# A change to a kernel

A Trainium2 kernel in raw Bass. Each change is traced through the code before it is run; then its result is given, and at the end why.

## The inputs

From the reference program:

~~~python
D_MODEL = 2048
BATCH = 1
SEQ = 256
DEPTH = 1
CHUNK = 64
Q_BLOCK = 128
ATTN_WIDTH = D_MODEL // 2
SSM_WIDTH = D_MODEL - ATTN_WIDTH
N_HEADS = 8
HEAD_DIM = ATTN_WIDTH // (2 * N_HEADS)
V_DIM = 2 * HEAD_DIM
ROT_DIM = HEAD_DIM // 4
ROPE_THETA = 500000.0
SSM_GROUP = 16
N_SSM_GROUPS = SSM_WIDTH // SSM_GROUP
SSM_STATE = 64
D_FF = 256 * ((8 * D_MODEL // 3 + 255) // 256)
IN_COLS = 3 * ATTN_WIDTH + SSM_WIDTH
N_MOD = 9
EPS = 1e-6
NEG_INF = -1e30
kernel_name = "hymba_diffattn_s5_macaron_block"
~~~

The reference program's inputs, by name, type and shape:

~~~text
x: float32 [1, 256, 2048]
c: float32 [1, 2048]
positions: int32 [1, 256]
w_ada: float32 [1, 2048, 18432]
b_ada: float32 [1, 18432]
ffn1_norm: float32 [1, 2048]
ffn1_w1: float32 [1, 2048, 5632]
ffn1_w3: float32 [1, 2048, 5632]
ffn1_w2: float32 [1, 5632, 2048]
mix_norm: float32 [1, 2048]
w_in: float32 [1, 2048, 4096]
q_norm: float32 [1, 64]
k_norm: float32 [1, 64]
lambda_q1: float32 [1, 64]
lambda_k1: float32 [1, 64]
lambda_q2: float32 [1, 64]
lambda_k2: float32 [1, 64]
attn_subln: float32 [1, 128]
ssm_a_re: float32 [1, 64, 64]
ssm_a_im: float32 [1, 64, 64]
ssm_log_dt: float32 [1, 64]
ssm_b_re: float32 [1, 64, 64, 16]
ssm_b_im: float32 [1, 64, 64, 16]
ssm_c_re: float32 [1, 64, 16, 64]
ssm_c_im: float32 [1, 64, 16, 64]
ssm_d: float32 [1, 64, 16]
w_glu: float32 [1, 1024, 1024]
b_glu: float32 [1, 1024]
ssm_out_norm: float32 [1, 1024]
w_out: float32 [1, 2048, 2048]
ffn2_norm: float32 [1, 2048]
ffn2_w1: float32 [1, 2048, 5632]
ffn2_w3: float32 [1, 2048, 5632]
ffn2_w2: float32 [1, 5632, 2048]
~~~

## The kernel

This version passes the check below. Parts that the changes do not touch are left out, as marked.

~~~python
from contextlib import ExitStack
import numpy as np
import concourse.bass as bass
from concourse import mybir
F32 = mybir.dt.float32
F32R = mybir.dt.float32r
I32 = mybir.dt.int32
ACT = mybir.ActivationFunctionType
ALU = mybir.AluOpType
AX = mybir.AxisListType
P = 128
D = 2048
T = 256
TT = T // P
KD = D // P
NB = 512
F = 5632
THIRDS = (4, 4, 3)
AW = 1024
SW = 1024
HEADS = 8
HD = 64
ROT = 16
GROUPS = 64
GC = 16
ST = 64
# ... lines 27 to 32 stand in the diff
TWO_PI = 2.0 * np.pi
C1 = 6.28125
C2 = float(np.float32(np.floor((TWO_PI - C1) * 2 ** 21) / 2 ** 21))
C3 = float(np.float32(TWO_PI - C1 - C2))
INV_FREQ = [float(v) for v in (np.float32(500000.0) ** (-np.arange(0, 16, 2, dtype=np.float32) / np.float32(16)))]
SIN_SCALE = float(np.nextafter(np.float32(TWO_PI), np.float32(0)))
FFN_QUADS = sum(8 * n + 4 * n for n in THIRDS)
Q_FFN1 = 0
Q_WIN = FFN_QUADS
Q_GLU = Q_WIN + 32
Q_OUT = Q_GLU + 4
Q_FFN2 = Q_OUT + 16
FFN_PAIRS = sum(n + 2 for n in THIRDS)
J_FFN1 = 0
J_WIN = FFN_PAIRS
J_GLU = J_WIN + 4
J_OUT = J_GLU + 1
J_FFN2 = J_OUT + 4
T_H1 = 0
T_FFN1 = 8
T_H2 = T_FFN1 + 2 * sum(THIRDS)
T_U = T_H2 + 8
# ... lines 55 to 60 left out
T_AO = T_A2 + 2 * HEADS - A_FIRST
T_H3 = T_AO + 4
T_FFN2 = T_H3 + 8
FIRST_STEP = 10
XA_OUT = 24
XA_FFN2 = XA_OUT + 16
# ... lines 67 to 74 left out
def build(nc, x, c, positions, w_ada, b_ada, ffn1_norm, ffn1_w1, ffn1_w3, ffn1_w2,
# ... lines 76 to 80 left out
    with ctx:
        def sb(name, shape, dt=F32):
            return ctx.enter_context(nc.sbuf_tensor(name, [P] + shape, dt))
        def overlay(first, *specs):
            with ExitStack() as s:
                if first:
                    s.enter_context(nc.sbuf_tensor(f"skip_{specs[0][0]}", [P, first // 4], F32))
# ... lines 88 to 90 left out
        X = sb("X", [TT, D])
        raw = sb("raw", [4, 4, NB])
# ... lines 93 to 107 left out
        cond = sb("cond", [KD])
# ... lines 109 to 127 left out
        gt_hi, gt_lo, s1, g, ada, acc, gate = overlay(
            0, ("gt_hi", [16, T], F32R), ("gt_lo", [16, T], F32R), ("s1", [TT, NB], F32),
            ("g", [TT, NB], F32), ("ada", [2, 4, NB], F32), ("acc", [2, 2, NB], F32), ("gate", [D], F32))
        (xs,) = overlay(0, ("xs", [TT, D], F32))
# ... lines 132 to 170 left out
        raw_landed = [sem(f"raw_landed{i}") for i in range(4)]
        ada_landed = [sem(f"ada_landed{i}") for i in range(2)]
# ... lines 173 to 176 left out
        ada_fma = sem("ada_fma")
# ... lines 178 to 185 left out
        x_added = sem("x_added")
# ... lines 187 to 197 left out
        xs_ready = sem("xs_ready")
# ... lines 199 to 246 left out
        ada_v, w1a, w3a, w2a = wv(w_ada), wv(ffn1_w1), wv(ffn1_w3), wv(ffn1_w2)
# ... lines 248 to 252 left out
        def cols512(v, k, n):
            return v[:, 4 * k:4 * k + 4, bass.ds(n * NB, NB)]
        def thirds(q0, j0, t0):
            blk = 0
            for n in THIRDS:
                yield blk, n, q0, q0 + 8 * n, j0, t0
                blk, q0, j0, t0 = blk + n, q0 + 12 * n, j0 + n + 2, t0 + 2 * n
        def looped(eng, n, body):
            body(0)
# ... lines 262 to 285 stand in the diff
            return small[:, 96 + 8 * (i % 2):104 + 8 * (i % 2)]
        def tile_steps(s):
            if s < FIRST_STEP:
                return []
            return range((s - FIRST_STEP) * NT // (32 - FIRST_STEP), (s + 1 - FIRST_STEP) * NT // (32 - FIRST_STEP))
        block = ctx.enter_context(nc.Block())
        @block.sync
        def _(sp):
# ... lines 294 to 304 stand in the diff
            col(ssm_a_re[0].rearrange("(r g) p -> r (g p)", g=2), 0, 32, 0)
            col(ssm_a_im[0].rearrange("(r g) p -> r (g p)", g=2), 32, 32, 0)
            sp.dma_start(small[64:96, 24:26], ssm_log_dt[0].rearrange("(r g) -> r g", g=2)).then_inc(small_in, 16)
            col(ffn1_norm.rearrange("a (k p) -> (a k) p", p=P), 16, 16, 1)
            col(mix_norm.rearrange("a (k p) -> (a k) p", p=P), 32, 16, 1)
            col(ffn2_norm.rearrange("a (k p) -> (a k) p", p=P), 48, 16, 1)
# ... lines 311 to 314 left out
            col(ba[128:144], 0, 16, 3)
            for dst, src in ((bnat_re, ssm_b_re), (bnat_im, ssm_b_im)):
                bv = src[0].rearrange("(r g) p c -> (g p) r c", g=2)
                sp.dma_start(dst[:], bv).then_inc(small_in, 16)
            for dst, src in ((cnat_re, ssm_c_re), (cnat_im, ssm_c_im)):
                cv = src[0].rearrange("(j g) c p -> (g c) j p", g=8)
# ... lines 321 to 349 stand in the diff
                if s == 4:
                    sp.wait_ge(tr_free, T_H2 + 8)
                    sp.dma_start(dskip[:], ssm_d.rearrange("a g c -> a (g c)").to_broadcast([P, SW]))\
                        .then_inc(mix_in, 16)
                    sp.dma_start(qkn[:, 0], q_norm.to_broadcast([P, HD])).then_inc(mix2_in, 16)
                    sp.dma_start(qkn[:, 1], k_norm.to_broadcast([P, HD])).then_inc(mix2_in, 16)
                    sp.wait_ge(gain_ones, 1)
                    for w, gain in enumerate((q_norm, k_norm)):
                        for p0 in (ROT, HD + ROT):
                            sp.dma_start(gain_col[p0:p0 + HD - ROT, w:w + 1],
                                         gain[:, ROT:HD].rearrange("a d -> d a")).then_inc(mix2_in, 16)
                    for i, v in enumerate((lambda_q1, lambda_k1, lambda_q2, lambda_k2)):
                        sp.dma_start(lamv[:, i], v.to_broadcast([P, HD])).then_inc(mix2_in, 16)
                    sp.dma_start(posi[:], positions.rearrange("a (t p) -> p (a t)", p=P),
                                 allow_slow_non_contiguous=True).then_inc(mix2_in, 16)
                    sp.dma_start(posr[:], positions.to_broadcast([P, T])).then_inc(mix2_in, 16)
            for s in range(4):
                load_quad(Q_GLU + s, 0, cols512(glu_v, s % 2, s // 2))
            sp.wait_ge(ysum_ready, 2)
            sp.dma_start(bglu_b[:], b_glu.to_broadcast([P, SW])).then_inc(mix2_in, 16)
            for s in range(16):
                load_quad(Q_OUT + s, 0, cols512(wout_v, 2 * (1 - s // 8) + s % 2, s // 2 % 4))
            ffn(2, Q_FFN2, J_FFN2, T_FFN2, w1b, w3b, w2b)
            for n in range(4):
                sp.wait_ge(x_added, XA_FFN2 + 16 + 2 * n + 2)
                sp.dma_start(out_v[:, :, n * NB:(n + 1) * NB], X[:, :, n * NB:(n + 1) * NB]).then_inc(out_done, 16)
            sp.wait_ge(out_done, 64)
# ... lines 377 to 383 stand in the diff
            def save_mod(b, db):
                act.wait_ge(cols_reduced, b + db + 1)
                nc.scalar.activation(mod[:, bass.ds(4 * b + 4 * db, 4)], misc[:, 0, 0:4], ACT.Copy).then_inc(mod_saved, 1)
            def h_norm(base, x_ready_n):
                if x_ready_n:
                    act.wait_ge(x_added, x_ready_n)
                else:
                    act.wait_ge(x_in, 16)
                for t in range(TT):
                    nc.scalar.activation(xs[:, t], X[:, t], ACT.Square, accum_out=ssq[:, t:t + 1]).then_inc(ssum, 1)
            def hi_scaled(bank, m, hi, k0, scale, bias):
                act.wait_ge(tr_written, bank + 1)
                for kk in range(2):
                    k = 2 * m + kk
                    last = nc.scalar.activation(hi[:, k0 + k], tr[:, bank % 2, kk * T:(kk + 1) * T], ACT.Identity,
                                                bias=bias(k), scale=scale(k))
                last.then_inc(tr_hi, 1)
            def hi_plain(bank, dst):
                act.wait_ge(tr_written, bank + 1)
                nc.scalar.activation(dst, tr[:, bank % 2], ACT.Copy).then_inc(tr_hi, 1)
            def h_make(sub, bank0):
                act.wait_ge(coef, sub + 1)
                for m in range(8):
                    hi_scaled(bank0 + m, m, h_hi, 0, lambda k: h_scale[:, k:k + 1], lambda k: h_shift[:, k:k + 1])
# ... lines 408 to 414 left out
            def ffn(layer, q0, j0, t0):
                for t, (blk, n, qu, qd, jp, tb) in enumerate(thirds(q0, j0, t0)):
                    def silu(i):
                        act.wait_ge(quads_used, qu + 4 + 8 * i)
                        if jp or not isinstance(i, int):
                            act.wait_ge(job_read[1], jp + i)
                        nc.scalar.activation(s1[:], acc_a[:], ACT.Silu).then_inc(job_read[0], 1)
# ... lines 422 to 434 stand in the diff
                        round_quad(qd + s, 0)
# ... lines 436 to 445 stand in the diff
                nc.scalar.activation(dst, pairs[j % 2][:], ACT.Copy).then_inc(job_read[j % 2], 1)
            def copy_bank(bank, dst):
                act.wait_ge(tr_written, bank + 1)
                nc.scalar.activation(dst, tr[:, bank % 2], ACT.Copy).then_inc(tr_free, 1)
            for i, (c0, n) in enumerate(((0, 96), (96, 73), (C_BADA, 128), (C_BADA + 128, 16))):
                act.wait_ge(cols_t, i + 1)
                nc.scalar.activation(cols[:, c0:c0 + n], tr[:, i % 2, 0:n], ACT.Copy).then_inc(cols_saved, 1)
                if i == 1:
                    act.wait_ge(cols_saved, 2)
                    nc.scalar.activation(cond[:], cols[:, C_COND:C_COND + 16], ACT.Silu).then_inc(cond_r, 1)
            act.wait_ge(cols_saved, 2)
            nc.scalar.activation(sc[:, 0], cols[:, C_LDT:C_LDT + 32], ACT.Exp).then_inc(act_c, 1)
            save_mod(0, 0)
# ... lines 459 to 463 left out
            act.wait_ge(act_c, 3)
            nc.scalar.activation(sc[:, 7], sc[:, 5], ACT.Sin, scale=-SIN_SCALE, bias=half_pi[:, 0:1])\
                .then_inc(act_c, 1)
            save_mod(1, 0)
            save_mod(2, 0)
            for i in range(8):
# ... lines 470 to 480 stand in the diff
            def step(ins):
                steps[0] += 1
                ins.then_inc(act_c, 1)
            def phase_parts(r):
                kp, xx, yy = parts[r % 2]
                if r >= 2:
# ... lines 487 to 509 left out
                step(nc.scalar.activation(ab[:], nf[:, r % 2], ACT.Abs))
                nc.scalar.activation(cs[r % 4][:, 1], nf[:, r % 2], ACT.Sin, scale=-SIN_SCALE)
                act.wait_ge(act_c, steps[0])
                nc.scalar.activation(cs[r % 4][:, 0], ab[:], ACT.Sin, scale=-SIN_SCALE, bias=half_pi[:, 0:1])\
                    .then_inc(cs_ready, 1)
            def gelu(hf):
                act.wait_ge(ysum_ready, hf + 1)
# ... lines 517 to 523 stand in the diff
                    for m in range(4):
                        copy_bank(T_U + m, ut[:, 2 * m:2 * m + 2].rearrange("p k t -> p (k t)"))
                if s == 0:
                    phase_parts(0)
                    phase_parts(1)
                if s == 1 or s == 2:
                    cos_sin(s - 1)
# ... lines 531 to 540 left out
            round_quad(Q_GLU + 1, 0)
            def squares(w, tok):
                for t in range(TT):
                    if w:
                        act.wait_ge(sq_read, t + 1)
                    nc.scalar.activation(sq[:, t], tok[:, t], ACT.Square).then_inc(sq_ready, 1)
# ... lines 547 to 557 left out
            round_quad(Q_GLU + 2, 0)
            save_gate(4, 0)
            round_quad(Q_GLU + 3, 0)
            sigmoid(0)
            round_quad(Q_OUT, 0)
# ... lines 563 to 570 left out
            round_quad(Q_OUT + 1, 0)
# ... lines 572 to 606 left out
            for s in range(8):
# ... lines 608 to 610 left out
                if s:
                    round_quad(Q_OUT + s + 1, 0)
                if steps:
                    attend(steps[1])
                if attention_steps(s) and attention_steps(s)[-1] == 2 * HEADS - 1:
                    output(2 * HEADS - 1)
            for m in range(4):
                bank = T_AO + m
                act.wait_ge(tr_written, bank + 1)
                nc.scalar.activation(h_hi[:, 2 * m:2 * m + 2].rearrange("p k t -> p (k t)"), tr[:, bank % 2], ACT.Copy,
# ... lines 621 to 626 stand in the diff
        @block.vector
        def _(dve):
            chain = [0]
            rms = [0]
            added = [0]
            v = nc.vector
            def link(ins):
                chain[0] += 1
                ins.then_inc(dve_c, 1)
                dve.wait_ge(dve_c, chain[0])
            def split_quad(q, di):
                dve.wait_ge(rounded, q + 1 + di)
                if q >= 2 or not isinstance(di, int):
                    dve.wait_ge(quads_used, q - 1 + di)
# ... lines 641 to 652 stand in the diff
                        dve.wait_ge(ada_fma, 16 * b + 16 * db + n - 1)
                        ins = v.scalar_tensor_tensor(dst, w, s, dst, ALU.mult, ALU.add)
                    ins.then_inc(ada_fma, 1)
            def coefficients(sub, norm_c):
                dve.wait_ge(mod_saved, 12 * sub + 8)
                s0 = 48 * sub
# ... lines 659 to 668 left out
            def h_norm(ss0, dst, src):
                for t in range(TT):
                    rms[0] += 1
                    dve.wait_ge(rms_out, rms[0])
                    v.tensor_scalar(dst[:, t], src[:, t], rstd[:, t:t + 1], None, ALU.mult).then_inc(xs_ready, 1)
            def lo_scaled(bank, m, hi, lo, k0, scale, bias, tmp):
                dve.wait_ge(tr_hi, hi_count(bank) + 1)
                for kk in range(2):
                    k = 2 * m + kk
                    ins = v.tensor_scalar(tmp[:, m % 2, kk * T:(kk + 1) * T], tr[:, bank % 2, kk * T:(kk + 1) * T],
# ... lines 679 to 686 left out
            def h_make(bank0):
                for m in range(8):
                    lo_scaled(bank0 + m, m, h_hi, h_lo, 0, lambda k: h_scale[:, k:k + 1],
                              lambda k: h_shift[:, k:k + 1], s1)
            def lo_gt(bank, dk, b):
                dve.wait_ge(tr_hi, hi_count(bank[0]) + b + 1 + bank[1])
                dst = bass.ds(4 * dk + 2 * b, 2)
                v.tensor_tensor(gt_lo[:, dst].rearrange("p k t -> p (k t)"), tr[:, b],
                                gt_hi[:, dst].rearrange("p k t -> p (k t)").bitcast(F32), ALU.subtract)\
                    .then_inc(tr_free, 1)
            def add_x(pair, pi, job_quads, n, gsem):
# ... lines 698 to 700 left out
                if added[0]:
                    dve.wait_ge(x_added, added[0])
# ... lines 703 to 707 left out
                for t in range(TT):
                    xn = X[:, t, n * NB:(n + 1) * NB]
                    v.tensor_tensor(xn, xn, g[:, t], ALU.add).then_inc(x_added, 1)
# ... lines 711 to 715 left out
            def ffn(layer, q0, j0, t0):
                for t, (blk, n, qu, qd, jp, tb) in enumerate(thirds(q0, j0, t0)):
                    def hidden(i, m):
                        dve.wait_ge(quads_used, qu + 8 + 8 * m)
                        dve.wait_ge(job_read[0], jp + m + 1)
                        dve.wait_ge(tr_written, tb + 2 * m)
                        v.tensor_tensor(g[:], s1[:], acc_b[:], ALU.mult).then_inc(job_read[1], 1)
                    def up(i):
                        peeled = isinstance(i, int)
# ... lines 725 to 738 stand in the diff
                    for s in range(4 * n):
                        if s == 1:
                            hidden(None, n - 1)
                        split_quad(qd + s, 0)
                        if s == 2:
                            for b in range(2):
                                lo_gt((tb, 2 * n - 2), n - 1, b)
                        if s % n == 0 and s:
# ... lines 747 to 754 stand in the diff
            v.memset(gain_col[:], 1.0).then_inc(gain_ones, 1)
            v.memset(magic[:, 1:2], -MAGIC)
            dve.wait_ge(small_in, SMALL_IN)
            v.tensor_copy(rows[64:96, 0].rearrange("p (g s) -> p g s", g=2),
                          small[64:96, 24:26].unsqueeze(2).to_broadcast([32, 2, ST])).then_inc(dt_spread, 1)
            dve.wait_ge(cond_r, 1)
# ... lines 761 to 811 left out
            def ssm_c():
                dve.wait_ge(const_ready, 2)
                for i in range(4):
                    dve.wait_ge(cols_t, 12 + i + 1)
                    dst = (c_re_t, c_im_t)[i // 2]
                    sgn = (1.0, -1.0)[i // 2]
                    src = tr[:, i % 2].rearrange("p (r g c) -> p r g c", g=2, c=GC)
                    for h in range(2):
# ... lines 820 to 834 stand in the diff
            gate_column(1, 1.0)
            def turn(r):
                dve.wait_ge(bu_ready, r + 1)
                dve.wait_ge(cs_ready, r + 1)
                bu = misc[:, r % 2].rearrange("p (a t) -> p a t", a=2)
                csr = cs[r % 4]
                if r:
# ... lines 842 to 869 left out
            def add_du(hf):
                dve.wait_ge(y_done, 16 * hf + 16)
                dve.wait_ge(u_scaled, 1)
                for t in range(TT):
                    dst = u_tok[:, t, hf * NB:(hf + 1) * NB]
                    ins = v.tensor_tensor(dst, tr[:, t], dst, ALU.add)
                ins.then_inc(ysum_ready, 1)
            def prepare_attention():
# ... lines 878 to 899 left out
                link(v.tensor_tensor(lamv[:, 2], lamv[:, 2], lamv[:, 3], ALU.mult))
                v.tensor_reduce(small[:, 0:1], lamv[:, 0], AX.X, ALU.add)
                v.tensor_reduce(small[:, 1:2], lamv[:, 2], AX.X, ALU.add).then_inc(lam_in, 1)
                dve.wait_ge(lam_ex, 1)
                link(v.tensor_tensor(small[:, 4:5], small[:, 3:4], small[:, 2:3], ALU.subtract))
                link(v.tensor_scalar(small[:, 4:5], small[:, 4:5], LAM_INIT, None, ALU.subtract))
# ... lines 906 to 912 stand in the diff
                    dve.wait_ge(trig_ready, 1)
                    for w in range(2):
                        for e, (fn, half) in enumerate(((0, 0), (1, 1), (1, 0), (0, 1))):
                            ins = v.tensor_tensor(rope_g[:, w, e], cs_pos[:, fn],
                                                  qkn[:, w, 8 * half:8 * half + 8].unsqueeze(1).to_broadcast([P, TT, 8]),
                                                  ALU.mult)
# ... lines 919 to 930 left out
            split_quad(Q_GLU + 1, 0)
            add_du(1)
            ss = qk_ss[:].rearrange("p (w t h) -> p w t h", w=2, t=TT)
            def sum_squares(w):
                for t in range(TT):
                    dve.wait_ge(sq_ready, 2 * w + t + 1)
                    v.tensor_reduce(ss[:, w, t], sq[:, t].rearrange("p (h d) -> p h d", d=HD), AX.X, ALU.add)\
                        .then_inc(sq_read, 1)
            def rotate(w, tok):
                for t in range(TT):
                    rms[0] += 1
                    dve.wait_ge(rms_out, rms[0])
                    tv = tok[:, t].rearrange("p (h d) -> p h d", d=HD)
# ... lines 944 to 959 left out
            split_quad(Q_GLU + 2, 0)
            rotate(0, q_tok)
            sum_squares(1)
            split_quad(Q_GLU + 3, 0)
# ... lines 964 to 979 left out
            split_quad(Q_OUT, 0)
            split_quad(Q_OUT + 1, 0)
            glu_gate(0)
            def maxima(i):
# ... lines 984 to 992 left out
                link(v.tensor_reduce(st[:, 6:8], sm[:, i % 2], AX.X, ALU.max))
# ... lines 994 to 1009 left out
            for i in range(A_FIRST):
                attend(i)
                if i == 1:
                    h_norm(4, u_tok, u_tok)
# ... lines 1014 to 1018 left out
            for s in range(8):
# ... lines 1020 to 1022 left out
                if s:
                    split_quad(Q_OUT + s + 1, 0)
# ... lines 1025 to 1033 left out
                                      ALU.mult)
            ins.then_inc(ao_ready, 1)
            out_sum(3)
            for m in range(4):
                lo_scaled(T_AO + m, m, h_hi, h_lo, 0, lambda k: small[:, 16:17], lambda k: small[:, 20:21], ev_tmp)
            for s in range(9, 16):
                split_quad(Q_OUT + s, 0)
# ... lines 1041 to 1046 stand in the diff
            ffn(2, Q_FFN2, J_FFN2, T_FFN2)
        @block.gpsimd
        def _(pool):
            g_ = nc.gpsimd
            chain = [0]
            rms = [0]
            def link(ins):
# ... lines 1054 to 1056 left out
            def inv_rms(ready, n, dst, src, width):
                pool.wait_ge(ready, n)
                link(g_.tensor_scalar(dst, src, 1.0 / width, EPS, ALU.mult, ALU.add))
                g_.tensor_tensor(dst, dst, small[:, 64:64 + dst.shape[-1]], ALU.pow).then_inc(rms_out, 1)
            def h_norm(ss0, width):
                for t in range(TT):
                    inv_rms(ssum, ss0 + t + 1, rstd[:, t:t + 1], ssq[:, t:t + 1], width)
            def gate_groups(sub, first=0, end=4):
                pool.wait_ge(gate_cols, sub + 1)
                for n in range(first, end):
# ... lines 1067 to 1084 left out
            h_norm(0, D)
            gate_groups(0)
            h_norm(2, D)
# ... lines 1088 to 1115 left out
            h_norm(4, SW)
            inv_rms(tr_free, T_AO, small[:, 32:48], small[:, 32:48], P)
            h_norm(6, D)
            gate_groups(2)
        @block.tensor
        def _(pe):
            mm = nc.tensor.matmul
            def quad(q, di, hi, lo, k0, pair, start, stop, middle=None):
                pe.wait_ge(split, q + 1 + di)
                r = q % 2
                for kk in range(4):
                    if kk == 2 and middle:
                        middle()
                    for t in range(TT):
                        st, sp_ = start and kk == 0, stop and kk == 3
                        bank = pairs[pair][:, t]
                        lh, ll = hi[:, k0 + kk, t * P:(t + 1) * P], lo[:, k0 + kk, t * P:(t + 1) * P]
                        mm(bank, lh, w_hi[:, r, kk], start=st, stop=False)
                        mm(bank, lh, w_lo[:, r, kk], start=False, stop=False)
                        last = mm(bank, ll, w_hi[:, r, kk], start=False, stop=sp_)
                last.then_inc(quads_used, 1)
            def transposes(bank, dbank, b, src):
                if isinstance(dbank, int) and bank + dbank < 2:
                    pass
                else:
                    pe.wait_ge(tr_free, bank - 1 + dbank)
                for kk in range(2):
# ... lines 1143 to 1158 stand in the diff
                                  start=(e == 0), stop=(e == 1))
                last.then_inc(cols_reduced, 1)
            def spread_gate(gg):
                pe.wait_ge(gate_diag, gg + 1)
# ... lines 1163 to 1169 stand in the diff
                        for b in range(2):
                            transposes(tb + b, 2 * m, b, lambda kk, tt: g[:, tt, (2 * b + kk) * P:(2 * b + kk + 1) * P])
                    def up(i):
                        peeled = isinstance(i, int)
                        for s in range(8):
                            if s % 4 == 0 and (jp or not peeled):
                                pe.wait_ge(job_read[s // 4], jp + i)
                            if t == 0 and peeled and s < 4:
                                pe.wait_ge(tr_free, t0 - 8 + 2 * s + 2)
# ... lines 1179 to 1186 stand in the diff
                        if k == 0:
                            pe.wait_ge(job_read[j % 2], jp + n + j // 2)
                            if t == 0:
                                spread_gate((0, 8)[layer - 1] + j)
                        if s == n - 1:
                            pe.wait_ge(tr_free, tb + 2 * n)
                        elif s == 0:
                            pe.wait_ge(tr_free, tb + 2 * n - 2)
# ... lines 1195 to 1202 stand in the diff
            for i, n in enumerate((96, 73, 128, 16)):
# ... lines 1204 to 1211 stand in the diff
                        pe.wait_ge(cols_saved, 4 + i - 1)
                        src = (bpad_re, bpad_im)[i // 4]
                        for kk in range(2):
                            m = 2 * (i % 4) + kk
                            last = nc.tensor.transpose(tr[:, i % 2, kk * P:(kk + 1) * P],
                                                       src[:, 4 * m:4 * m + 4].rearrange("p a b -> p (a b)"), ident[:])
                        last.then_inc(cols_t, 1)
                if b == 3:
                    for i in range(4):
                        if i < 2:
                            pe.wait_ge(cols_saved, 12)
                        else:
                            pe.wait_ge(c_saved, i - 1)
                        for kk in range(4):
                            last = nc.tensor.transpose(tr[:, i % 2, kk * P:(kk + 1) * P],
# ... lines 1227 to 1235 stand in the diff
                p0, k = 32 * (r % 4), r // 4
                for e, bt in enumerate((bt_re, bt_im)):
                    last = mm(misc[:, r % 2, e * T:(e + 1) * T], bt[p0:p0 + 32, k], ut[p0:p0 + 32, k],
                              start=True, stop=True, tile_position=(p0, 0))
                last.then_inc(bu_ready, 1)
            def read_out(r):
# ... lines 1242 to 1249 left out
            for s in range(32):
# ... lines 1251 to 1253 left out
                if j == 0:
                    pe.wait_ge(tr_free, T_H2 + 2 * k + 2)
                steps = list(tile_steps(s))
                def middle():
                    if steps:
                        if steps[0]:
                            read_out(steps[0] - 1)
                        if len(steps) > 1 and steps[1] + 2 < NT:
                            drive(steps[1] + 2)
# ... lines 1263 to 1268 stand in the diff
                    drive(0)
                    drive(1)
                if len(steps) > 1:
                    read_out(steps[0])
            read_out(NT - 1)
            rows_to_cols(T_YG, 4, u_tok, 2, yg_ready)
# ... lines 1275 to 1284 left out
            rows_to_cols(T_QK, 4, q_tok, 1, qk_ready)
            spread_gate(6)
            rows_to_cols(T_QK + 4, 4, k_tok, 2, qk_ready)
# ... lines 1288 to 1301 left out
            def heads_out(i):
                pe.wait_ge(at_ready, i + 1)
                for kk in range(2):
                    last = mm(tr[:, i % 2, T:T + P], at[:, i % 2, kk * P:(kk + 1) * P],
                              v_tok[:, kk, (i // 2) * P:(i // 2 + 1) * P], start=(kk == 0), stop=(kk == 1))
                last.then_inc(o_ready, 1)
            def attend(i):
# ... lines 1309 to 1312 left out
                for kk in range(2):
                    last = nc.tensor.transpose(tr[:, i % 2, kk * P:(kk + 1) * P], aw[:, i % 2, kk * P:(kk + 1) * P],
# ... lines 1315 to 1324 left out
            rows_to_cols(T_Y2, 4, u_tok, 6, xs_ready)
            for s in range(16):
# ... lines 1327 to 1333 left out
                steps = attention_steps(s)
                quad(Q_OUT + s, 0, h_hi, h_lo, 4 * k, hj % 2, s % 2 == 0, s % 2 == 1,
                     (lambda: attend(steps[0])) if steps else None)
                if steps:
                    attend(steps[1])
                    if steps[1] == 2 * HEADS - 1:
                        heads_out(steps[1])
# ... lines 1341 to 1348 stand in the diff
        "w_out", "ffn2_norm", "ffn2_w1", "ffn2_w3", "ffn2_w2"]
def kernel(**inputs):
    import numpy as _np
    import concourse.bacc as _bacc
    from concourse import mybir as _mybir
    from concourse.bass_utils import run_bass_kernel_spmd as _run
    nc = _bacc.Bacc("TRN2", target_bir_lowering=False, num_devices=1)
# ... lines 1356 to 1364 left out
~~~

## The check

Each version is built for the chip and then run in the instruction-level simulator with its race detector on. The run must end, and the outputs must be finite and agree with the reference within bounds. A version can fail by a data race, a semaphore race, a deadlock, NaN or inf, wrong values, a read of memory that it has not written, or a refusal by the build. The simulator fills memory that was never written with NaN and refuses most reads of bytes that still belong to an earlier tile. The race detector takes semaphore waits and drains, with what follows from them, as order. Queue order serves between TensorE's matmuls and transposes, except in the row-tile case below; on another engine it does not order a compute instruction's write after an earlier compute instruction's read, whatever the distance. It also counts as data races, when nothing orders them, two engines on one PSUM bank and 32-partition quadrant, reads included; two matmuls from different row tiles of one tiling mode into one bank and quadrant; and two Pool instructions in which different Q7 cores both read or both write the same 16 partitions, the cores being counted from each operand's start partition. A wait on an engine's compute instruction covers its earlier compute instructions. Most reads of SBUF or PSUM bytes last written under another tensor's name are refused, padding included.

## Change 1, to the kernel above

~~~diff
--- before.py
+++ after.py
@@ -27,6 +27,7 @@
 NT = GROUPS * ST // P
 EPS = 1e-6
 LAM_INIT = 0.8 - 0.6
+ADA_FIRST = 8
 NEG = -1e30
 MAGIC = 1.5 * 2.0 ** 23
 MAGIC16 = 1.5 * 2.0 ** 7
@@ -262,24 +263,37 @@
             if n > 1:
                 with eng.Fori(1, n) as i:
                     body(i)
+        ADA_UP1 = [8, 19, 26]
+        ADA_DOWN1 = [16, 23, 29]
+        ADA_UP2 = 32
+        def ada_up(layer, t, s, i):
+            if layer == 1 and t == 0:
+                return ADA_UP1[0] + s // 4, 2 * i, s % 4, s // 4, False
+            if s < 4 and (layer == 1 or t == 0):
+                return (ADA_UP1[t], i, s, 1, True) if layer == 1 else (ADA_UP2, i, s, 0, not isinstance(i, int))
+            return None
+        def ada_down(layer, t, s):
+            if layer == 1 and s < 12:
+                return ADA_DOWN1[t] + s // 4, 0, s % 4, s // 4 % 2, False
+            return None
         def ada_done_up(layer, t, s, i):
-            if layer == 1:
+            if layer == 1 and t == 0:
                 if s == 4:
-                    return [(ADA_UP1[t], 2 * i)]
+                    return [(ADA_UP1[0], 2 * i, 0)]
                 if s == 0 and not isinstance(i, int):
-                    return [(ADA_UP1[t] - 1, 2 * i)]
-            elif t == 0 and s == 4:
-                return [(ADA_UP2, i)]
+                    return [(ADA_UP1[0] - 1, 2 * i, 1)]
+            elif s == 4 and layer == 1:
+                return [(ADA_UP1[t], i, 1)]
+            elif s == 4 and t == 0:
+                return [(ADA_UP2, i, 0)]
             return []
         def ada_done_down(layer, t, s):
-            if layer == 1 and s == 0:
-                return [(ADA_UP1[t] + 2 * THIRDS[t] - 1, 0)]
-            if layer == 1 and t == 0 and s in (4, 12):
-                return [(ADA_DOWN1[s // 12], 0)]
+            if layer == 1 and t == 0 and s == 0:
+                return [(ADA_UP1[0] + 2 * THIRDS[0] - 1, 0, 1)]
+            if layer == 1 and s in (4, 8, min(12, 4 * THIRDS[t] - 1)):
+                m = (s + 1) // 4 - 1
+                return [(ADA_DOWN1[t] + m, 0, m % 2)]
             return []
-        ADA_UP1 = [8, 18, 26]
-        ADA_DOWN1 = [16, 17]
-        ADA_UP2 = 32
         def attention_steps(s):
             return [A_FIRST + 2 * s, A_FIRST + 2 * s + 1] if A_FIRST + 2 * s < 2 * HEADS else []
         def stat(i):
@@ -294,11 +308,18 @@
             def load_quad(q, di, src):
                 if q >= 4 or not isinstance(di, int):
                     sp.wait_ge(split, q - 3 + di)
+                else:
+                    sp.wait_ge(ada_fma, 4 * (ADA_FIRST * 4 - 4 + q) + 4)
                 sp.dma_start(raw[:, q % 4], src).then_inc(raw_landed[q % 4], 16)
             def load_ada(b, db, k):
-                if 4 * b + k >= 2:
+                if 4 * b + k >= 4 * ADA_FIRST + 2 or not isinstance(db, int):
                     sp.wait_ge(ada_fma, 4 * (4 * b + k) - 4 + 16 * db)
                 sp.dma_start(ada[:, k % 2], cols512(ada_v, k, b + db)).then_inc(ada_landed[k % 2], 16)
+            def load_first_ada(b):
+                for k in range(4):
+                    if not isinstance(b, int):
+                        sp.wait_ge(ada_fma, 16 * b + 4 * k - 12)
+                    sp.dma_start(raw[:, k], cols512(ada_v, k, b)).then_inc(raw_landed[k], 16)
             def col(src, r0, n, tile, width=P):
                 sp.dma_start(rows[r0:r0 + n, tile, 0:width], src).then_inc(small_in, 16)
             col(c.rearrange("a (k p) -> (a k) p", p=P), 0, 16, 1)
@@ -321,29 +342,23 @@
                 for h in range(2):
                     sp.dma_start(dst[:, :, 64 * h:64 * h + 64], cv).then_inc(small_in, 16)
             sp.dma_start(X[:], x_v).then_inc(x_in, 16)
-            for b in range(2):
-                for k in range(4):
-                    load_ada(b, 0, k)
-            with sp.Fori(0, 3) as i:
-                for b in range(2):
-                    for k in range(4):
-                        load_ada(2 + b, 2 * i, k)
+            looped(sp, ADA_FIRST, load_first_ada)
             def ffn(layer, q0, j0, t0, w1, w3, w2):
                 for t, (blk, n, qu, qd, _, _) in enumerate(thirds(q0, j0, t0)):
                     def up(i):
                         for s in range(8):
                             load_quad(qu + s, 8 * i, cols512((w1, w3)[s // 4], s % 4, blk + i))
-                            if layer == 1:
-                                load_ada(ADA_UP1[t] + s // 4, 2 * i, s % 4)
-                            elif t == 0 and s < 4:
-                                if s == 0 and isinstance(i, int):
-                                    sp.wait_ge(x_added, XA_FFN2)
-                                load_ada(ADA_UP2, i, s)
+                            if layer == 2 and t == 0 and s == 0 and isinstance(i, int):
+                                sp.wait_ge(x_added, XA_FFN2)
+                            a = ada_up(layer, t, s, i)
+                            if a:
+                                load_ada(*a[:3])
                     looped(sp, n, up)
                     for s in range(4 * n):
                         load_quad(qd + s, 0, cols512(w2[:, 4 * blk:4 * (blk + n)], s % n, s // n))
-                        if layer == 1 and t == 0 and s // 4 in (0, 2):
-                            load_ada(ADA_DOWN1[s // 8], 0, s % 4)
+                        a = ada_down(layer, t, s)
+                        if a:
+                            load_ada(*a[:3])
             ffn(1, Q_FFN1, J_FFN1, T_FFN1, w1a, w3a, w2a)
             for s in range(32):
                 load_quad(Q_WIN + s, 0, cols512(win_v, s % 4, WIN_JOBS[s // 4]))
@@ -377,7 +392,7 @@
         @block.scalar
         def _(act):
             def round_quad(q, di):
-                act.wait_ge(raw_landed[q % 4], 16 * (q // 4 + 1) + 4 * di)
+                act.wait_ge(raw_landed[q % 4], 16 * (ADA_FIRST + q // 4 + 1) + 4 * di)
                 if q >= 2 or not isinstance(di, int):
                     act.wait_ge(quads_used, q - 1 + di)
                 nc.scalar.activation(w_hi[:, q % 2], raw[:, q % 4], ACT.Copy).then_inc(rounded, 1)
@@ -422,13 +437,14 @@
                     def up(i):
                         peeled = isinstance(i, int)
                         for s in range(8):
-                            round_quad(qu + s, 8 * i)
+                            if not (t == 0 and peeled and s < 2):
+                                round_quad(qu + s, 8 * i)
                             if s == 2 and not peeled:
                                 for b in range(2):
                                     hi_gt((tb, 2 * i - 2), i - 1, b)
                             if s == 5:
                                 silu(i)
-                            for b, db in ada_done_up(layer, t, s - 1, i):
+                            for b, db, _ in ada_done_up(layer, t, s - 1, i):
                                 save_mod(b, db)
                     looped(act, n, up)
                     for s in range(4 * n):
@@ -436,10 +452,12 @@
                         if s == 2:
                             for b in range(2):
                                 hi_gt((tb, 2 * n - 2), n - 1, b)
-                        for b, db in ada_done_down(layer, t, s - 1):
+                        for b, db, _ in ada_done_down(layer, t, s - 1):
                             save_mod(b, db)
                         if t == 0 and s % n == 1:
                             save_gate((0, 8)[layer - 1] + s // n, s // n)
+                    for b, db, _ in ada_done_down(layer, t, 4 * n - 1):
+                        save_mod(b, db)
             def save_proj(j):
                 act.wait_ge(quads_used, Q_WIN + 4 * j + 4)
                 dst = (u_tok, q_tok, k_tok, v_tok)[j // 2][:, :, (j % 2) * NB:(j % 2 + 1) * NB]
@@ -470,11 +488,15 @@
                 act.wait_ge(cols_t, 4 + i + 1)
                 dst = (bt_re, bt_im)[i // 4][:, 2 * (i % 4):2 * (i % 4) + 2].rearrange("p a b -> p (a b)")
                 nc.scalar.activation(dst, tr[:, i % 2, 0:256], ACT.Copy).then_inc(cols_saved, 1)
-            for b in range(3, 8):
+            h_norm(0, 0)
+            for b in range(3, ADA_FIRST):
                 save_mod(b, 0)
-            h_norm(0, 0)
+            round_quad(Q_FFN1, 0)
+            round_quad(Q_FFN1 + 1, 0)
             h_make(0, T_H1)
             ffn(1, Q_FFN1, J_FFN1, T_FFN1)
+            round_quad(Q_WIN, 0)
+            round_quad(Q_WIN + 1, 0)
             h_norm(1, 24)
             h_make(1, T_H2)
             steps = [5]
@@ -517,7 +539,8 @@
                 yv = u_tok[:, :, hf * NB:(hf + 1) * NB]
                 nc.scalar.activation(yv, yv, ACT.Gelu_apprx_tanh).then_inc(yg_ready, 1)
             for s in range(33):
-                round_quad(Q_WIN + s, 0)
+                if s >= 2:
+                    round_quad(Q_WIN + s, 0)
                 if s % 4 == 1 and s > 4:
                     save_proj(s // 4 - 1)
                 if s == 9:
@@ -621,6 +644,8 @@
                                      scale=small[:, 16:17]).then_inc(tr_hi, 1)
             for s in range(9, 16):
                 round_quad(Q_OUT + s, 0)
+            round_quad(Q_FFN2, 0)
+            round_quad(Q_FFN2 + 1, 0)
             h_norm(2, XA_FFN2)
             h_make(2, T_H3)
             ffn(2, Q_FFN2, J_FFN2, T_FFN2)
@@ -641,12 +666,17 @@
                 v.tensor_tensor(w_lo[:, q % 2], raw[:, q % 4], w_hi[:, q % 2].bitcast(F32), ALU.subtract)\
                     .then_inc(split, 1)
             def ada_quad(b, db, k, buf, strict=False):
-                dve.wait_ge(ada_landed[k % 2], 16 * (2 * b + k // 2 + 1) + 32 * db)
+                if b < ADA_FIRST:
+                    src = raw[:, k]
+                    dve.wait_ge(raw_landed[k], 16 * (b + 1))
+                else:
+                    src = ada[:, k % 2]
+                    dve.wait_ge(ada_landed[k % 2], 16 * (2 * (b - ADA_FIRST) + k // 2 + 1) + 32 * db)
                 if k == 0 and b >= 2:
                     dve.wait_ge(cols_reduced, b + db if strict else b - 1 + db)
                 for kk in range(4):
                     n = 4 * k + kk
-                    dst, w, s = acc[:, buf, n % 2], ada[:, k % 2, kk], cond[:, n:n + 1]
+                    dst, w, s = acc[:, buf, n % 2], src[:, kk], cond[:, n:n + 1]
                     if n < 2:
                         ins = v.tensor_scalar(dst, w, s, None, ALU.mult)
                     else:
@@ -725,14 +755,14 @@
                         for s in range(8):
                             if s == 1 and not peeled:
                                 hidden(i, i - 1)
-                            split_quad(qu + s, 8 * i)
+                            if not (t == 0 and peeled and s < 2):
+                                split_quad(qu + s, 8 * i)
                             if s == 2 and not peeled:
                                 for b in range(2):
                                     lo_gt((tb, 2 * i - 2), i - 1, b)
-                            if layer == 1:
-                                ada_quad(ADA_UP1[t] + s // 4, 2 * i, s % 4, s // 4)
-                            elif t == 0 and s < 4:
-                                ada_quad(ADA_UP2, i, s, 0, strict=not peeled)
+                            a = ada_up(layer, t, s, i)
+                            if a:
+                                ada_quad(*a)
                     looped(dve, n, up)
                     if t == 0:
                         gate_column(2 * (layer - 1), 0.5)
@@ -747,8 +777,9 @@
                             j = s // n - 1
                             add_x(j % 2, jp + n + j // 2, qd + n * (j + 1), j,
                                   ((0, 8)[layer - 1] + j + 1) if t == 0 else None)
-                        if layer == 1 and t == 0 and s // 4 in (0, 2):
-                            ada_quad(ADA_DOWN1[s // 8], 0, s % 4, s // 8)
+                        a = ada_down(layer, t, s)
+                        if a:
+                            ada_quad(*a)
                     add_x(1, jp + n + 1, qd + 4 * n, 3, ((0, 8)[layer - 1] + 4) if t == 0 else None)
             v.memset(half_pi[:], float(np.pi / 2))
             v.memset(magic[:, 0:1], MAGIC)
@@ -820,15 +851,20 @@
                         hp, hc = slice(64 * h, 64 * h + 64), slice(GC * h, GC * h + GC)
                         ins = v.tensor_scalar(dst[hp, 16 * (i % 2):16 * (i % 2) + 16, hc], src[hp, :, h], sgn, None, ALU.mult)
                     ins.then_inc(c_saved, 1)
-            for b in range(8):
+            for b in range(ADA_FIRST):
                 for k in range(4):
                     ada_quad(b, 0, k, b % 2)
                 if b < 4:
                     (ssm_rates, ssm_f, ssm_b, ssm_c)[b]()
+                if b == 5:
+                    h_norm(0, xs, X)
             coefficients(0, C_N1)
-            h_norm(0, xs, X)
+            split_quad(Q_FFN1, 0)
+            split_quad(Q_FFN1 + 1, 0)
             h_make(T_H1)
             ffn(1, Q_FFN1, J_FFN1, T_FFN1)
+            split_quad(Q_WIN, 0)
+            split_quad(Q_WIN + 1, 0)
             coefficients(1, C_N2)
             h_norm(2, xs, X)
             h_make(T_H2)
@@ -906,7 +942,8 @@
                 link(v.tensor_scalar(small[:, 16:17], cols[:, C_SUBLN:C_SUBLN + 1], 1.0 - LAM_INIT, None, ALU.mult))
                 link(v.memset(small[:, 20:21], 0.0))
             for s in range(33):
-                split_quad(Q_WIN + s, 0)
+                if s >= 2:
+                    split_quad(Q_WIN + s, 0)
                 if s == 6:
                     prepare_attention()
                 if s == FIRST_STEP:
@@ -1041,6 +1078,8 @@
                 if s % 2 == 0:
                     out_sum(s // 2 - 1)
             out_sum(7)
+            split_quad(Q_FFN2, 0)
+            split_quad(Q_FFN2 + 1, 0)
             coefficients(2, C_N3)
             h_norm(6, xs, X)
             h_make(T_H3)
@@ -1143,16 +1182,15 @@
                     for t in range(TT):
                         last = nc.tensor.transpose(tr[:, b, kk * T + t * P:kk * T + (t + 1) * P], src(kk, t), ident[:])
                 last.then_inc(tr_written, 1)
-            def rows_to_cols(bank0, n, tok, xs_n, srcsem):
+            def rows_to_cols(bank0, n, tok, xs_n, srcsem, first=0):
                 pe.wait_ge(srcsem, xs_n)
-                for m in range(n):
+                for m in range(first, n):
                     transposes(bank0 + m, 0, (bank0 + m) % 2,
                                lambda kk, t: tok[:, t, (2 * m + kk) * P:(2 * m + kk + 1) * P])
-            def reduce_ada(b, db):
+            def reduce_ada(b, db, buf):
                 pe.wait_ge(ada_fma, 16 * b + 16 + 16 * db)
                 if not (isinstance(db, int) and b + db == 0):
                     pe.wait_ge(mod_saved, b + db)
-                buf = b % 2
                 for j in range(4):
                     for e in range(2):
                         last = mm(misc[:, 0, j:j + 1], acc[:, buf, e, j * P:(j + 1) * P], ones[:, 0:1],
@@ -1163,7 +1201,7 @@
                 if gg:
                     pe.wait_ge(gate_saved, gg)
                 mm(misc[:, 1], ones[:], diag[:], start=True, stop=True).then_inc(gate_bcast, 1)
-            def ffn(layer, q0, j0, t0):
+            def ffn(layer, q0, j0, t0, xs_n):
                 for t, (blk, n, qu, qd, jp, tb) in enumerate(thirds(q0, j0, t0)):
                     def hidden_t(m):
                         pe.wait_ge(job_read[1], jp + m + 1)
@@ -1179,8 +1217,10 @@
                             quad(qu + s, 8 * i, h_hi, h_lo, 4 * (s % 4), s // 4, s % 4 == 0, s % 4 == 3)
                             if s == 0 and not peeled:
                                 hidden_t(i - 1)
-                            for b, db in ada_done_up(layer, t, s, i):
-                                reduce_ada(b, db)
+                            if t == 0 and peeled and s < 2:
+                                rows_to_cols(t0 - 8, 6 + 2 * s, xs, xs_n, xs_ready, 4 + 2 * s)
+                            for a in ada_done_up(layer, t, s, i):
+                                reduce_ada(*a)
                     looped(pe, n, up)
                     for s in range(4 * n):
                         j, k = s // n, s % n
@@ -1195,8 +1235,8 @@
                         quad(qd + s, 0, gt_hi, gt_lo, 4 * k, j % 2, k == 0, k == n - 1)
                         if s == 0:
                             hidden_t(n - 1)
-                        for b, db in ada_done_down(layer, t, s):
-                            reduce_ada(b, db)
+                        for a in ada_done_down(layer, t, s):
+                            reduce_ada(*a)
             pe.wait_ge(const_ready, 1)
             pe.wait_ge(small_in, SMALL_IN)
             pe.wait_ge(dt_spread, 1)
@@ -1204,8 +1244,8 @@
                 if i >= 2:
                     pe.wait_ge(cols_saved, i - 1)
                 nc.tensor.transpose(tr[:, i % 2, 0:n], rows[0:n, i], ident[0:n, 0:n]).then_inc(cols_t, 1)
-            for b in range(8):
-                reduce_ada(b, 0)
+            for b in range(ADA_FIRST):
+                reduce_ada(b, 0, b % 2)
                 if b == 2:
                     pe.wait_ge(b_pad, 3)
                     for i in range(8):
@@ -1227,9 +1267,9 @@
                                                        (cnat_re, cnat_im)[i // 2][:, 4 * (i % 2) + kk], ident[:])
                         last.then_inc(cols_t, 1)
             pe.wait_ge(c_saved, 4)
-            rows_to_cols(T_H1, 8, xs, 2, xs_ready)
-            ffn(1, Q_FFN1, J_FFN1, T_FFN1)
-            rows_to_cols(T_H2, 8, xs, 4, xs_ready)
+            rows_to_cols(T_H1, 4, xs, 2, xs_ready)
+            ffn(1, Q_FFN1, J_FFN1, T_FFN1, 2)
+            rows_to_cols(T_H2, 4, xs, 4, xs_ready)
             def drive(r):
                 if r >= 2:
                     pe.wait_ge(bu_read, r - 1)
@@ -1263,6 +1303,8 @@
                 if steps and steps[0] + 2 < NT:
                     drive(steps[0] + 2)
                 quad(Q_WIN + s, 0, h_hi, h_lo, 4 * k, j % 2, k == 0, k == 3, middle)
+                if s < 2:
+                    rows_to_cols(T_H2, 6 + 2 * s, xs, 4, xs_ready, 4 + 2 * s)
                 if s == 8:
                     rows_to_cols(T_U, 4, u_tok, J_WIN + 1, job_read[1])
                     pe.wait_ge(tr_free, T_U + 4)
@@ -1341,8 +1383,8 @@
                 if s == 7:
                     pe.wait_ge(tr_free, T_AO)
                     rows_to_cols(T_AO, 4, ao, 1, ao_ready)
-            rows_to_cols(T_H3, 8, xs, 8, xs_ready)
-            ffn(2, Q_FFN2, J_FFN2, T_FFN2)
+            rows_to_cols(T_H3, 4, xs, 8, xs_ready)
+            ffn(2, Q_FFN2, J_FFN2, T_FFN2, 8)
 _INS = ["x", "c", "positions", "w_ada", "b_ada", "ffn1_norm", "ffn1_w1", "ffn1_w3", "ffn1_w2", "mix_norm", "w_in",
         "q_norm", "k_norm", "lambda_q1", "lambda_k1", "lambda_q2", "lambda_k2", "attn_subln", "ssm_a_re", "ssm_a_im",
         "ssm_log_dt", "ssm_b_re", "ssm_b_im", "ssm_c_re", "ssm_c_im", "ssm_d", "w_glu", "b_glu", "ssm_out_norm",
~~~

### Trace

1. Hunks in order.
- `ADA_FIRST = 8` added; tables become `ADA_UP1 = [8, 19, 26]`, `ADA_DOWN1 = [16, 23, 29]`, with `ada_up`/`ada_down` giving (block, db, k, acc buffer, strict) and the done functions now carrying the buffer.
- SP: blocks 0..7 land in `raw` on `raw_landed`; quads 0..3 wait `ada_fma`; `load_ada` serves blocks 8 and up.
- ACT: `round_quad` offset by 8; the first two quads of FFN1, W_IN and FFN2 are rounded early; `h_norm(0, 0)` goes before `save_mod(3)`; one trailing `save_mod` loop.
- DVE: `ada_quad` chooses raw or ada; early splits; `h_norm(0, xs, X)` after block 5.
- PE: `rows_to_cols` gains `first`, and transposes are interleaved after quads 0 and 1; `reduce_ada` gains `buf`.

2. Do the blocks cover everything once? There are 9*2048/512 = 36. Prologue 0..7; t=0 up gives 8+s//4+2i, so 8..15; down 16..18; t=1 up 19..22, down 23..25; t=2 (n=3) up 26..28, down 29..31, as s<12 covers exactly 4n; layer 2 gives 32..35. All 36, in increasing order.

3. `raw` in the prologue. Trip b=0 has no wait. Trip b=1, k=0 waits 16+0-12=4, the end of block 0 k=0; b=7, k=3 waits 112+12-12=112, the end of block 6 k=3. DVE waits `raw_landed[k]` at 16*(b+1), at most 128, and SP never has two loads in flight on one slot. Quad q<4 waits 4*(28+q)+4: q=0 gives 116, block 7 k=0 done; q=3 gives 128. `round_quad` then waits 16*(8+0+1)=144 for q<4. In a register trip di=8i adds 32i, two loads per slot. These counts agree.

4. `ada` from block 8. Blocks 8 k=0,1 go without a wait into unused slots. Block 8 k=2 (index 34) waits 132 = 128+4, which frees slot 0. DVE waits 16*(2*(b-8)+k//2+1)+32db: block 8 k=0 16, k=2 32, block 9 k=0 48. At block 32, k=0, SP waits 4*128-4=508, the end of block 31 k=2, last user of slot 0. The `x_added` wait for layer 2 is kept in front. The tensor's first bytes are at offset 40 KiB in its overlay (16+16+4+4), beyond the 16 KiB of `xs`.

5. Does `acc` suffer with the new parities? 16, 17, 18 use 0, 1, 0; 19..22 use 1 with strict waits on the preceding block; 23, 24, 25 use 0, 1, 0; block 24 waits `cols_reduced` 23, so block 22 has been read. 25 waits 24, so 23 is read. 26..28 use 1, strict; 29, 30, 31 use 0, 1, 0, block 30 waiting 29. Block 32 peeled is non-strict on buffer 0, just after block 31 on buffer 0: it waits only 31, which covers blocks 0..30. Suspicious; but DVE first runs `coefficients(2, C_N3)`, whose `dve.wait_ge(mod_saved, 12 * sub + 8)` is 32, and `save_mod(31)` follows `cols_reduced` 32. Closed there.

6. PE buffers. `ada_done_up` t=0: (8,2i,0) at s=4; (7,2i,1) at s=0 for i>=1 is blocks 9, 11, 13; block 15 at down s=0 with buffer 1. Other up passes give buffer 1, layer 2 buffer 0. Down: s=4, 8, 12 give m=0, 1, 2; for n=3 s=11 gives 12//4-1=2. All match the writers. ACT saves at s-1, and the extra `ada_done_down(layer, t, 4 * n - 1)` catches s=11 for n=3 and nothing for n=4 (15).

7. Deadlock among these? Block 31 k=0 on DVE at s=8 waits 30 reductions; PE reduced block 29 at s=4. PE at s=11 waits `ada_fma` 512, given at DVE s=11. Its `mod_saved` 31 comes from ACT at s=9, after PE's s=8. Block 20, strict at i=1 s=0, waits block 19, reduced at i=0 s=4. No cycle.

8. Early split: `split` no longer implies `h_hi`/`h_lo` are ready for PE. Quad 0 reads k 0..3, quad 1 reads 4..7. The retained `pe.wait_ge(tr_free, t0 - 8 + 2 * s + 2)` gives 2, 4, 6, 8 for FFN1, the banks with DVE's last reads. W_IN has `T_H2 + 2 * k + 2`; layer 2 has t0-8 = T_H3. The increment itself sits in omitted lines of `lo_scaled`, unaltered. PE sends banks 0..3, quad 0, banks 4,5 (`first`=4, n=6), quad 1, banks 6,7, quad 2 needing 6 banks freed. Each is already issued before its wait. ACT and DVE have rounded and split quads 0,1 before `h_make`, so quads 0,1 never wait on anything after banks 4..7.

9. `s1` is the DVE temporary in `h_make`; ACT writes it in `silu(0)` after 4 quads used. Quad 2 needs DVE split 3, issued after all of `h_make`; a wait on an engine's compute instruction covers its earlier compute instructions. `xs` shares bytes with `gt_hi`; PE's last `xs` transposes come after quad 1, while `hi_gt` waits a later FFN bank of `tr_written`. Ordered.

10. FFN2 early: SP loads its quad 0, then waits `x_added` 40 before quad 1. ACT's second early round therefore waits for `out_sum(7)`; DVE runs that before its own early split, and ACT's remaining Q_OUT rounds precede. No cycle. For W_IN, `split_quad(Q_WIN)` waits FFN1's preceding quads, which PE completes. SP's s=4 wait on T_H2+8 needs quads 0,1 only, already loaded.

11. `h_norm(0)` early. ACT writes Square into `xs`, Pool makes `rms_out`, DVE writes `xs` after that: ordered, and PE waits `xs_ready` 2. DVE reaches it after block 5, needing only reductions through 3, hence saves through 2, which precede ACT's `h_norm`. The Pool lines before its `h_norm(0, D)` are partly left out. Also unseen is whether a prologue tensor such as `cnat_re` lies over `xs`; PE reads it after block 3, which the earlier ACT position covered and the new one does not. Nothing printed places it there.

12. Operands: `raw[:, k]` is [P,4,NB] F32, so `src[:, kk]` has the same shape as the ada slice, both SBUF; legal. New PSUM accesses stay in `misc[:, 0]`, guarded by `mod_saved`; `drive` comes after `h_make` whose ACT writes follow `save_mod(31)`.

13. Weighing: no printed line yields a fault. The riskiest access is quad 0's read of `h_hi`/`h_lo` after the early split, closed by the `tr_free` wait on PE; next is `acc` buffer 0 at block 32, closed by `coefficients`. The remaining doubt is the unseen placement of prologue tensors against the earlier `xs` writes, which would be a race. The forecast is a pass.

Verdict before the run: it passes the check (chance of passing: 82 in 100).

### Result

The version passed the check.

## Why change 1 passed

A near version failed with a data race:

~~~text
RaceCondition: Single-core race (core 0)
WRITE(ada) without proper synchronization with prior op WRITE(ada) that updates ada_landed0 to 64, but this WRITE only waited on ada_landed0 >= 48. Both are SDMA packets (numbered per (queue, engine) ring, over the whole run, in the order their producers registered them): prior is packets on HWDGE queue of SP (qSPDynamicHW) engines 0,1,2,3,4,5,6,7,8,9,10,11,12,13,14,15 (#63 on engine 0); current is packets on HWDGE queue of SP (qSPDynamicHW) engines 0,1,2,3,4,5,6,7,8,9,10,11,12,13,14,15 (#67 on engine 0): same ring (engine 0), but no packet from #63 up to (not including) #67 carries DMB or WB, [cut]
[cut]
~~~

From that version to this one:

~~~diff
--- before.py
+++ after.py
@@ -313,5 +313,5 @@
                 sp.dma_start(raw[:, q % 4], src).then_inc(raw_landed[q % 4], 16)
             def load_ada(b, db, k):
-                if 4 * b + k >= 4 * ADA_FIRST + 2:
+                if 4 * b + k >= 4 * ADA_FIRST + 2 or not isinstance(db, int):
                     sp.wait_ge(ada_fma, 4 * (4 * b + k) - 4 + 16 * db)
                 sp.dma_start(ada[:, k % 2], cols512(ada_v, k, b + db)).then_inc(ada_landed[k % 2], 16)
~~~

The easiest place to break was `load_ada` in FFN1's register trips. There b is still `ADA_UP1[0]` = 8 while `db` = 2*i, so `4 * b + k >= 4 * ADA_FIRST + 2` compares 32 or 33 with 34 and is false for k = 0 and 1, although the block is 10, 12 or 14. The clause `or not isinstance(db, int)` makes those trips wait.

At i=1, k=0 the wait is 4*32-4+32 = 156, the end of block 9, k=2. DVE did that part only after `ada_landed[0]` >= 64, so the slot's previous load has landed and been read. For k=1 it is 160.

Without the clause, the last `ada_fma` waits inherited are 148 (block 9, k=2) and 152 (k=3), which prove only block 9, k=0 and 1, hence `ada_landed[0]` >= 48. The message says exactly that: the prior write raises ada_landed0 to 64, the current one has 48. The pair is likely block 9, k=2 against block 10, k=0.

The deciding rule is on the DMA skill page and, for this pair, in the message: two DMA writes of the same bytes on one ring are not ordered by the ring; a wait that follows from the first one's completion semaphore orders them. Only the literal trip may skip the wait, since slots 0 and 1 are then unused.

The trace in hindsight. The forecast was right. Steps 3, 5 to 7 and 8 carry the pass: the counts for `raw`, `acc` and the `tr_free` waits recompute as written. Step 4 has the right numbers (132, 508) but takes `load_ada` only in literal trips ("Blocks 8" and "block 32, k=0"); it ran no register trip of it, so it never reached block 10 or the clause that guards it, and step 13 ranked `h_hi`/`h_lo` riskiest instead. Steps 8 and 11 leaned on left-out lines (the `lo_scaled` increment; what lies over `xs`). The pass settles both doubts for the simulator; a chip was not run.

To carry over. When a guard skips a semaphore wait for the first loads by testing a literal block index, run it in the register trips too, where the literal stays the same and the offset carries the progress.
